# A change to a kernel

A Trainium2 kernel in Tile. Each change is traced through the code before it is run; then its result is given, and at the end why.

## The inputs

From the reference program:

~~~python
D_MODEL = 1024
BATCH = 1
SEQ = 1024
DEPTH = 1
ATT_HEADS = 8
ATT_KV_HEADS = 2
ATT_HEAD_DIM = 64
ATT_GROUP = ATT_HEADS // ATT_KV_HEADS
ATT_Q_DIM = ATT_HEADS * ATT_HEAD_DIM
ATT_KV_DIM = ATT_KV_HEADS * ATT_HEAD_DIM
WINDOW = 128
ATT_BLOCK = 128
ROPE_DIM = ATT_HEAD_DIM // 4
ROPE_THETA = 500000.0
GLA_HEADS = 4
GLA_KEY_DIM = D_MODEL // 2
GLA_VAL_DIM = D_MODEL
GLA_DK = GLA_KEY_DIM // GLA_HEADS
GLA_DV = GLA_VAL_DIM // GLA_HEADS
GLA_GATE_RANK = 16
GLA_GATE_NORM = 16.0
GLA_CHUNK = 64
N_EXPERTS = 16
EXPERT_FF = D_MODEL
CAPACITY_FACTOR = 2
PLE_DIM = 256
EPS = 1e-6
IN_SIZES = (ATT_Q_DIM, ATT_KV_DIM, ATT_KV_DIM,
            GLA_KEY_DIM, GLA_KEY_DIM, GLA_VAL_DIM, GLA_VAL_DIM,
            GLA_GATE_RANK, GLA_GATE_RANK, D_MODEL, D_MODEL)
IN_DIM = ATT_Q_DIM + 2 * ATT_KV_DIM + 2 * GLA_KEY_DIM + 2 * GLA_VAL_DIM + 2 * GLA_GATE_RANK + 2 * D_MODEL
kernel_name = "hybrid_swa_gla_ecmoe_block"
_drawn_inputs = setup_inputs
def setup_inputs(seed: int = 0) -> dict:
    key = jax.random.key(seed)
    ks = jax.random.split(key, 32)
    f32 = jnp.float32
    L, D = DEPTH, D_MODEL
    def w(k, shape, fan_in):
        return jax.random.normal(k, shape, f32) * (fan_in ** -0.5)
    def gain(k, shape):
        return 1.0 + 0.1 * jax.random.normal(k, shape, f32)
    x = jax.random.normal(ks[0], (BATCH, SEQ, D), f32)
    p = jax.random.normal(ks[1], (L, BATCH, SEQ, PLE_DIM), f32)
    offsets = jax.random.randint(ks[2], (BATCH, 1), 0, 1024, dtype=jnp.int32)
    positions = jnp.arange(SEQ, dtype=jnp.int32)[None, :] + offsets
    return {
        "x": x,
        "p": p,
        "positions": positions,
        "norm_mix": gain(ks[3], (L, D)),
        "w_in": w(ks[4], (L, D, IN_DIM), D),
        "gla_gate_up_fwd": w(ks[5], (L, GLA_GATE_RANK, GLA_KEY_DIM), GLA_GATE_RANK),
        "gla_gate_bias_fwd": 1.0 + 0.5 * jax.random.normal(ks[6], (L, GLA_KEY_DIM), f32),
        "gla_gate_up_bwd": w(ks[7], (L, GLA_GATE_RANK, GLA_KEY_DIM), GLA_GATE_RANK),
        "gla_gate_bias_bwd": 1.0 + 0.5 * jax.random.normal(ks[8], (L, GLA_KEY_DIM), f32),
        "attn_sink": 0.5 * jax.random.normal(ks[9], (L, ATT_HEADS), f32),
        "gla_norm": gain(ks[10], (L, GLA_VAL_DIM)),
        "w_branch_attn": w(ks[11], (L, ATT_Q_DIM, D), ATT_Q_DIM),
        "w_branch_gla": w(ks[12], (L, GLA_VAL_DIM, D), GLA_VAL_DIM),
        "w_out": w(ks[13], (L, D, D), D),
        "norm_ffn": gain(ks[14], (L, D)),
        "w_router": w(ks[15], (L, D, N_EXPERTS), D),
        "w_exp_gate": w(ks[16], (L, N_EXPERTS, D, EXPERT_FF), D),
        "w_exp_up": w(ks[17], (L, N_EXPERTS, D, EXPERT_FF), D),
        "w_exp_down": w(ks[18], (L, N_EXPERTS, EXPERT_FF, D), EXPERT_FF),
        "norm_ple": gain(ks[19], (L, D)),
        "w_ple_gate": w(ks[20], (L, D, D), D),
        "w_ple": w(ks[21], (L, PLE_DIM, D), PLE_DIM),
        "norm_final": gain(ks[22], (D,)),
    }
def setup_inputs(seed=0):
    import zlib
    import numpy as np
    out = dict(_drawn_inputs(seed))
    spreads = {}
    factors = {'attn_sink': 8.0, 'norm_ple': 3.221}
    for name, (base, spread) in spreads.items():
        noise = np.random.default_rng([zlib.crc32(name.encode()), seed]).standard_normal(out[name].shape)
        drawn = base * np.exp(spread * noise) if base else spread * noise
        out[name] = __import__('jax').numpy.asarray(drawn.astype(out[name].dtype))
    for name, factor in factors.items():
        out[name] = (out[name] * factor).astype(out[name].dtype)
    return out
~~~

## The kernel

This version passes the check below. Parts that the changes do not touch are left out, as marked.

~~~python
import math
from contextlib import ExitStack, contextmanager
from functools import partial
import concourse.bass as bass
import concourse.tile as tile
from concourse import mybir
from concourse._compat import with_exitstack
F32 = mybir.dt.float32
F32R = mybir.dt.float32r
BF16 = mybir.dt.bfloat16
I32 = mybir.dt.int32
U8 = mybir.dt.uint8
# ... lines 13 to 16 left out
X = mybir.AxisListType.X
T = 1024
NT = 8
D = 1024
KC = 8
EPS = 1e-6
NE = 16
# ... lines 24 to 30 left out
    def tile(self, shape, dt, behind=0, **kw):
        n = math.prod(shape[1:])
        if self.behind:
            at = behind // SIZE[dt]
            t = self.pool.tile([shape[0], n + self.behind // SIZE[dt]], dt, **kw)[:, at:at + n]
            return self.shaped(t, shape)
        per = 128 // SIZE[dt]
        if n % per == 0:
            return self.pool.tile(shape, dt, **kw)
        return self.shaped(self.pool.tile([shape[0], -(-n // per) * per], dt, **kw)[:, 0:n], shape)
# ... lines 41 to 56 left out
):
# ... lines 58 to 61 left out
    norm_ffn, w_router, w_eg, w_eu, w_ed = norm_ffn[0], w_router[0], w_eg[0], w_eu[0], w_ed[0]
    norm_ple, w_pg, w_ple = norm_ple[0], w_pg[0], w_ple[0]
    out = out[0]
    def pool(name, bufs=1, side=None, space=None, behind=0):
# ... lines 66 to 74 left out
    ctx.enter_context(tc.tile_pool(name="edge", bufs=1, side="right")).tile([128, 24], F32, name="edge")
    const = ctx.enter_context(pool("const"))
    small = ctx.enter_context(pool("small", bufs=3))
    ctx.enter_context(tc.tile_pool(name="edge_small", bufs=1)).tile([128, EDGE_SMALL], F32, name="edge_small")
    dram = ctx.enter_context(pool("dram", space=DRAM))
    ps = ctx.enter_context(pool("ps", bufs=2, space=PSUM))
    wraw = ctx.enter_context(pool("wraw", bufs=2))
    BUFS = {"mm": 2, "tr": 2, "a": 2, "b": 2}
    def bank(tag="mm"):
        return ps.tile([128, 512], F32, tag=tag, name="ps_" + tag, bufs=BUFS[tag])
    def bcast_row(ap1d, n):
        return bass.AP(tensor=ap1d.tensor, offset=ap1d.offset, ap=[[0, 128], [1, n]])
    in_order, behind = [False], [None]
    def on_pe(ins):
        if in_order[0]:
            if behind[0] is not None:
                tc.add_manual_dep(ins.ins, behind[0].name,
# ... lines 92 to 95 left out
    def matmul(*args, **kw):
        return on_pe(nc.tensor.matmul(*args, **kw))
    def turn(*args):
        return on_pe(nc.tensor.transpose(*args))
    def split(hi, lo, src, eng=nc.vector):
        return nc.scalar.copy(hi, src), eng.tensor_sub(lo, src, hi)
    def mm3(out_ps, sh, sl, mh, ml, start, stop):
        matmul(out_ps, sh, mh, start=start, stop=False)
        matmul(out_ps, sh, ml, start=False, stop=False)
        matmul(out_ps, sl, mh, start=False, stop=stop)
    def rstd_of(ssum, n, n_col=1, sp=None, eng=nc.vector):
        sp = sp or small
        shape = [128, n_col]
# ... lines 109 to 112 left out
        eng.tensor_scalar(t.bitcast(I32), v.bitcast(I32), 1, None, op0=ALU.logical_shift_right)
# ... lines 114 to 126 left out
    ident = const.tile([128, 128], F32, name="ident")
    nc.gpsimd.memset(ident, 1.0)
    nc.gpsimd.affine_select(ident, ident, pattern=[[1, 128]], compare_op=ALU.is_equal,
                            fill=0.0, base=0, channel_multiplier=-1)
# ... lines 131 to 139 left out
    gnorm, nfcol, plcol, posc = cols[:, 0:8], cols[:, 16:24], cols[:, 24:32], cols[:, 32:40]
# ... lines 141 to 152 left out
        pt = bank("a")
# ... lines 154 to 166 left out
    tok = const.tile([128, NT, 2], BF16, name="tok")
# ... lines 168 to 171 left out
    whl = ctx.enter_context(pool("whl", bufs=4, behind=256))
    def piece(loads, kc=KC, n=256, hl=None, cuts=1, eng=nc.vector, behind=0):
        raw = wraw.tile([128, kc, n], F32, tag="raw", name="raw")
        h, l = [(hl or whl).tile([128, kc, n], F32R, tag=x if hl else "hi", name=x, behind=behind)
                for x in ("wh", "wl")]
        for i in range(cuts):
            ks = slice(i * kc // cuts, (i + 1) * kc // cuts)
            for c0, ap in loads:
                nc.sync.dma_start(raw[:, ks, c0:c0 + ap.shape[1]], ap.rearrange("(c p) n -> p c n", p=128)[:, ks])
        for i in range(cuts):
            ks = slice(i * kc // cuts, (i + 1) * kc // cuts)
# ... lines 183 to 189 left out
    def proj_T(ps_ap, w, half, c0, src=None, nk=KC):
# ... lines 191 to 257 left out
        pt = bank("a")
# ... lines 259 to 275 left out
    with pool("wqp", behind=256) as wqp, pool("pro", bufs=2) as pro, pool("pro1") as pro1:
        nmix = gp.tile([128, D], F32, tag="sgr", name="nmix", bufs=2)
        ss = pro1.tile([128, NT], F32, name="ssx")
        xts = []
        def load_x(t):
            xt = pro.tile([128, D], F32, name="xt", bufs=4)
# ... lines 282 to 356 left out
    def z_proj():
        with pool("zw") as zw:
# ... lines 359 to 397 left out
            nc.vector.scalar_tensor_tensor(U[96:128], U[96:128].bitcast(F32), him[96:128], ul[96:128],
                                           op0=ALU.mult, op1=ALU.add)
    gate_proj(0, 0, new_sg)
    z_proj()
    with pool("lp") as lp:
        one = lp.tile([128, 128], F32, name="one")
        nc.gpsimd.memset(one, 1.0)
        for h in range(4):
# ... lines 406 to 409 left out
            for u in (3, 2, 1, 0):
                pp = bank("a")
# ... lines 412 to 419 left out
            for u in (3, 2, 1, 0):
                nc.vector.tensor_sub(lt[:, u], lm[:, u], lt[:, u])
                for c in range(4):
# ... lines 423 to 426 left out
                    nc.vector.tensor_tensor_scan(a, one, b, 0.0, op0=ALU.mult, op1=ALU.add)
# ... lines 428 to 436 left out
    def q_tile(t):
        pt = bank("tr")
        for c in range(4):
            turn(pt[:, c * 128:(c + 1) * 128], qts[t][:, c * 128:(c + 1) * 128], ident)
        qhl = ap2.tile([128, 2, 4, 128], F32R, name="qT")
        pt = pt.rearrange("p (c t) -> p c t", c=4)
# ... lines 443 to 448 left out
    def attn_block(b):
# ... lines 450 to 456 left out
        ks = slice(lo_b * 128, (hi_b + 1) * 128)
        n = nk * 128
        sinks = [v.rearrange("p (g c) -> p g c", g=2) for v in (sinkb, nsink)]
        for cp in range(2):
            cs = slice(2 * cp, 2 * cp + 2)
            sm = [[ap2.tile([128, 384], F32, name="sm", bufs=6) for _ in range(2)] for _ in range(2)]
            nmx = small.tile([128, 2, 2], F32, name="nmx")
            den = small.tile([128, 2, 2], F32, name="den")
            for c in range(2):
                hc = 2 * cp + c
                pss = [bank("a") for _ in range(2)]
                for g in range(2):
                    matmul(pss[g][:, 0:n], qhl[:, g, hc], kT_h[:, g, ks], start=True, stop=False)
                for g in range(2):
                    r = slice(g * 64, g * 64 + 64)
                    matmul(pss[g][:, 0:n], qhl[r, g, hc], kT_l[r, ks], start=False, stop=False)
# ... lines 473 to 477 left out
                for g in range(2):
                    nm = nmx[:, g, c:c + 1]
                    nc.vector.tensor_reduce(nm, pss[g][:, 0:n], axis=X, op=ALU.max, negate=True)
                    nc.vector.tensor_scalar(nm, nm, 0.125, sinks[1][:, g, hc:hc + 1], op0=ALU.mult, op1=ALU.min)
                    nc.scalar.activation(sm[g][c][:, 0:n], pss[g][:, 0:n], AF.Exp, bias=nm, scale=0.125,
# ... lines 483 to 489 left out
            for g in range(2):
                for c in range(2):
                    nc.vector.tensor_scalar(sm[g][c][:, 0:n], sm[g][c][:, 0:n], rd[:, g, c:c + 1],
                                            None, op0=ALU.mult)
            po = bank("b")[:, 0:256]
            for j in range(nk):
                pt = bank("tr")
                for g in range(2):
                    for c in range(2):
                        o = (g * 2 + c) * 128
                        turn(pt[:, o:o + 128], sm[g][c][:, j * 128:(j + 1) * 128], ident)
                pT = ap2.tile([128, 512], F32, name="PT", bufs=3)
                nc.scalar.copy(pT, pt)
                for g in range(2):
                    r = slice(g * 64, g * 64 + 64)
                    matmul(po[r], va[:, lo_b + j, r], pT[:, g * 256:g * 256 + 256],
                                     start=j == 0, stop=j == nk - 1)
            qs = slice((b % 4) * 128, (b % 4) * 128 + 128)
            split(ah[:, cs, qs], al[:, cs, qs], po.rearrange("p (c t) -> p c t", c=2))
    def m1_half(half, q):
        wba_v = w_ba.rearrange("(g c d) n -> g d c n", g=2, d=64)
        hs = slice(half * 512, half * 512 + 512)
        raw = wraw.tile([128, 4, 512], F32, tag="raw", name="raw")
        for g in range(2):
            nc.sync.dma_start(raw[g * 64:(g + 1) * 64], wba_v[g][:, :, q * 512:(q + 1) * 512])
        wh, wl = [whl.tile([128, 4, 512], F32R, tag="hi", name=x) for x in ("wh", "wl")]
        split(wh, wl, raw)
        for c2 in range(2):
            sg = gp.tile([128, 2, 512], F32, tag="sgr", name="sgr", bufs=2)
            rows = slice(q * 512 + c2 * 256, q * 512 + c2 * 256 + 256)
            nc.sync.dma_start(sg, sg_d[0, rows, hs].rearrange("(c p) t -> p c t", p=128))
            for c in range(2):
                pm = bank("mm")
                proj_T(pm, (wh, wl), 0, (c2 * 2 + c) * 128, src=atT[half], nk=4)
                nc.vector.scalar_tensor_tensor(sg[:, c], sg[:, c], 1.0, pm, op0=ALU.add, op1=ALU.mult)
            nc.gpsimd.dma_start(m1_d[rows, hs].rearrange("(c p) t -> p c t", p=128), sg)
    fill = {2: [lambda: gate_proj(0, 3, new_sg)], 3: [lambda: gate_proj(1, 0, new_sg)], 4: [lambda: gate_proj(1, 1, new_sg)], 5: [lambda: m1_half(0, 0)], 6: [lambda: m1_half(0, 1)]}
    q_tile(0)
    for b in range(NT):
# ... lines 529 to 531 left out
        for f in fill.get(b, ()):
# ... lines 533 to 542 left out
    def gla_head(h):
# ... lines 544 to 547 left out
        for u in range(4):
            pv = bank().rearrange("p (a n) -> p a n", a=2)
# ... lines 550 to 552 left out
            split(v_h[:, tt], v_l[:, tt], pv)
# ... lines 554 to 556 left out
        Q = {}
        def half_qk(half):
            qr = g1.tile([128, 512], F32, name="qr")
            kr = g1.tile([128, 512], F32, name="kr")
            pq = bank()
            proj_T(pq, w_qk, half, 0)
            nc.scalar.mul(qr, pq, 128.0 ** -0.5)
            pk = bank()
# ... lines 565 to 567 left out
        def quarter(u, qr, kr):
# ... lines 569 to 584 left out
            split(qf[0], qf[1], ep[:, 0])
            split(qb[0], qb[1], ep[:, 1])
            pt = bank("tr")
            for i in range(4):
                turn(pt[:, i * 128:(i + 1) * 128],
                                    en.rearrange("p d l -> p (d l)")[:, i * 128:(i + 1) * 128], ident)
# ... lines 591 to 593 left out
            split(ktk[0], ktk[1], pt4)
# ... lines 595 to 597 left out
        def state(prev, f, kv):
            w = g2.tile([128, 256], F32, name="st", bufs=2)
            if prev is None:
                nc.vector.tensor_copy(w, kv)
            else:
                nc.vector.scalar_tensor_tensor(w, prev[0], prev[1], kv, op0=ALU.mult, op1=ALU.add)
            sh = g2.tile([128, 256], F32R, name="sh", bufs=2)
            sl = g2.tile([128, 256], F32R, name="sl", bufs=2)
            nc.scalar.mul(sh, w, f)
            nc.vector.scalar_tensor_tensor(sl, w, f, sh.bitcast(F32), op0=ALU.mult, op1=ALU.subtract)
            return (w, f), (sh, sl)
        st, sp = None, None
# ... lines 610 to 617 left out
        def intra(u):
            ensure(u)
            _, _, ep, en, _ = Q[u]
            pa = bank("a").rearrange("p (d c l) -> p d c l", d=2, c=2)
# ... lines 622 to 631 left out
            split(amh, aml, am)
            AM[u] = amh, aml
        intra(3)
        for u in (3, 2, 1, 0):
            qf, qb, _, _, ktk = Q[u]
            amh, aml = AM[u]
            po = bank("b").rearrange("p (a n) -> p a n", a=2)
            for j in (1, 0):
# ... lines 640 to 642 left out
                pk = bank("a").rearrange("p (d n) -> p d n", d=2)
                if n > 0:
                    mm3(pk[:, 1], ktk[0][:, 1, j], ktk[1][:, 1, j], v_h[:, n], v_l[:, n], True, True)
# ... lines 646 to 648 left out
                    st, sp = state(st, f, pk[:, 1])
                if n < 7:
                    mm3(pk[:, 0], ktk[0][:, 0, j], ktk[1][:, 0, j], v_h[:, n], v_l[:, n], True, True)
# ... lines 652 to 654 left out
                mm3(po[:, j], amh[:, j], aml[:, j], v_h[:, n], v_l[:, n], True, old is None)
                if old is not None:
                    mm3(po[:, j], qb[0][:, ls], qb[1][:, ls], old[0], old[1], False, True)
            nc.scalar.copy(oa[:, 2 * u:2 * u + 2], po)
        w_r = piece([(0, w_in[:, C_RG + h * 256:C_RG + (h + 1) * 256])])
        w_g = gate_piece(1, 3) if h == 3 else None
        st, sp = None, None
        for n in range(1, 8):
            f = small.tile([128, 1], F32, name="ff")
            nc.vector.tensor_mul(f, egm[:, 0, n - 1:n], em[:, h, 0, n:n + 1])
            st, sp = state(st, f, kvf[:, n - 1])
            po = bank("b")
            qf = Q[n // 2][0]
            ls = slice((n % 2) * 128, (n % 2) * 128 + 128)
            mm3(po[:, 0:256], qf[0][:, ls], qf[1][:, ls], sp[0], sp[1], True, True)
            nc.vector.tensor_add(oa[:, n], po[:, 0:256], oa[:, n])
        rT = g2.tile([128, 2, T], F32, name="rT")
        for c in range(2):
            for half in range(2):
                pr = bank()
                proj_T(pr, w_r, half, c * 128)
                th = g2.tile([128, 512], F32, name="th")
                nc.scalar.activation(th, pr, AF.Tanh, scale=0.5)
                nc.vector.scalar_tensor_tensor(rT[:, c, half * 512:half * 512 + 512], th, 1.0, pr,
                                               op0=ALU.add, op1=ALU.mult)
        dst = rT if h < 3 else wraw.tile([128, 2, T], F32, tag="raw", name="raw")
        ss = small.tile([128, NT], F32, name="ss8")
        for n in range(NT):
            jk = g2.tile([128, 256], F32, tag="am", name="jk")
            nc.scalar.activation(jk, oa[:, n], AF.Square, accum_out=ss[:, n:n + 1])
        rs = rstd_of(ss, 256, NT)
        for n in range(NT):
            nc.vector.tensor_scalar(oa[:, n], oa[:, n], rs[:, n:n + 1], None, op0=ALU.mult)
        for c in range(2):
            for half in range(2):
                pt = bank("tr")
                for i in range(4):
                    turn(pt[:, i * 128:(i + 1) * 128],
                                        oa[:, half * 4 + i, c * 128:(c + 1) * 128], ident)
# ... lines 694 to 703 left out
    rawX = ctx.enter_context(pool("rawX", bufs=2))
    rawA = ctx.enter_context(pool("rawA", bufs=4))
    rawB = ctx.enter_context(pool("rawB", bufs=2))
    rawE = ctx.enter_context(pool("rawE", bufs=2))
    def slot(p, shape, dt=F32):
        return p.tile([128, *shape], dt, tag="hi" if p is whl else "raw", name="slot")
    def parts(raw, shape, pools, eng=nc.vector):
        hi, lo = [slot(p, shape, F32R) for p in pools]
        nc.scalar.copy(hi, raw)
        if eng is None:
            nc.vector.tensor_sub(lo[:, 0:2], raw[:, 0:2], hi[:, 0:2])
            nc.gpsimd.tensor_sub(lo[:, 2:4], raw[:, 2:4], hi[:, 2:4])
        else:
            eng.tensor_sub(lo, raw, hi)
        return hi, lo
    last_load = [None]
    def loaded(p, shape, ap, queue=nc.sync):
        raw = slot(p, shape)
        last_load[0] = queue.dma_start(raw, ap.rearrange("(c p) n -> p c n", p=128)).ins
        return raw
    def mpiece(w, k0, c0, rawp, pools, eng=nc.vector, gain=None, queue=nc.sync):
        raw = loaded(rawp, (4, 512), w[k0 * 128:(k0 + 4) * 128, c0:c0 + 512], queue)
        if gain is None:
            return parts(raw, (4, 512), pools, eng)
        hi, lo = [slot(p, (4, 512), F32R) for p in pools]
        for k in range(4):
            g = gain[:, k0 + k:k0 + k + 1]
            nc.scalar.mul(hi[:, k], raw[:, k], g)
            nc.vector.scalar_tensor_tensor(lo[:, k], raw[:, k], g, hi[:, k].bitcast(F32), op0=ALU.mult, op1=ALU.subtract)
        return hi, lo
    LL, AA = (whl, whl), (rawA, rawA)
    def bg_load(q, p):
        return loaded(p, (KC, 256), w_bg[:, q * 256:(q + 1) * 256])
    bg = [parts(bg_load(0, rawX), (KC, 256), LL)]
    oT = []
    for h, rp in enumerate((rawX, wraw, rawX)):
        oT.append(parts(loaded(rp, (2, T), oT_d[h * 256:(h + 1) * 256]), (2, T), AA if h < 2 else (rawB, rawB)))
    after_oT = last_load[0]
    oT.append(parts(oT_last, (2, T), (rawE, rawE)))
    with pool("sgp", bufs=2, side="right") as sgp:
        gate_proj(1, 3, lambda: [sgp.tile([128, 512], F32, name="sgh") for _ in range(2)], w_g)
    sA.close()
    rawC = ctx.enter_context(pool("rawC", bufs=4, side="right"))
    sM = ExitStack()
    mg = sM.enter_context(pool("mg", bufs=2, side="right"))
    mT = [slot(rawC, (KC, 256)) for _ in range(4)]
    for q in range(4):
        if q + 1 < 4:
            bg.append(parts(bg_load(q + 1, wraw if q == 0 else rawX), (KC, 256), LL))
        wh, wl = bg[q]
        rows = slice(q * 256, q * 256 + 256)
        sg2, m12, pms = [], [], {}
        for half in range(2):
# ... lines 757 to 759 left out
            with tc.issue_after(after_oT):
                nc.sync.dma_start(sg, sg_d[1, rows, hs].rearrange("(c p) t -> p c t", p=128))
                nc.sync.dma_start(m1, m1_d[rows, hs].rearrange("(c p) t -> p c t", p=128))
            sg2.append(sg)
            m12.append(m1)
        groups = [(half, c) for half in range(2) for c in range(2)]
        if q == 0:
            order = [(k, g) for k in range(KC) for g in groups]
        else:
            order = [(k, (half, c)) for half in range(2) for k in range(KC) for c in range(2)]
        for k, (half, c) in order:
            if k == 0:
                pms[half, c] = bank("b" if half else "mm")
            hs = slice(half * 512, half * 512 + 512)
            cs = slice(c * 128, c * 128 + 128)
            mm3(pms[half, c], wh[:, k, cs], wl[:, k, cs], oT[k // 2][0][:, k % 2, hs], oT[k // 2][1][:, k % 2, hs],
                k == 0, k == KC - 1)
            if k == KC - 1:
                sg = sg2[half][:, c]
                nc.vector.scalar_tensor_tensor(sg, sg, 1.0, pms[half, c], op0=ALU.add, op1=ALU.mult)
# ... lines 780 to 782 left out
    wo = {(0, 0): mpiece(w_out, 0, 0, wraw, LL)}
    for k, c, pl in ((1, 0, AA), (0, 1, AA), (1, 1, LL)):
        wo[k, c] = mpiece(w_out, 4 * k, 512 * c, wraw if c else rawX, pl)
    sM.close()
    TW = D + NE + 1
    h_d = dram.tile([T, D], F32, name="h_d")
    pw_d = dram.tile([T, D], F32, name="pw_d")
# ... lines 790 to 794 left out
    nffn = o2.tile([128, D], F32, name="nffn", bufs=1)
    nc.sync.dma_start(nffn, bcast_row(norm_ffn, D))
    wr = o1.tile([128, KC, 32], F32, name="wr")
    nc.vector.memset(wr, 0.0)
    nc.sync.dma_start(wr[:, :, 0:NE], w_router.rearrange("(c p) e -> p c e", p=128))
    affA = o1.tile([128, NT, NE], F32, name="affA")
    for k in range(KC):
# ... lines 802 to 809 left out
    def largest(src, dst, n):
        for r in range(n // 8):
            m8 = dst[:, 8 * r:8 * r + 8]
            nc.vector.max(m8, src)
            if r < n // 8 - 1:
                nc.vector.match_replace(out=src, in_to_replace=m8, in_values=src, imm_value=-1.0)
# ... lines 816 to 827 left out
    def joined(dst, a, b, free):
        n = a.shape[-1]
# ... lines 830 to 833 left out
    def beside(src, n, pairs):
        for a, b in pairs:
            nc.vector.tensor_copy(other[a * 32:a * 32 + 16, 0:n], src[b * 32:b * 32 + 16, 0:n])
# ... lines 837 to 849 left out
    def four_tiles():
# ... lines 851 to 854 left out
        merged(s[0:NE], other[0:NE], slice(0, NE), top)
    def two_tiles():
        s = sorted_tiles(4)
        beside(s, 128, ((0, 2),))
        s = merged(s[0:NE], other[0:NE], slice(0, NE), b2)
        merged(top[0:NE], s, slice(0, NE), top)
    def one_tile(t):
        s = sorted_tiles(t)
        beside(s, 64, ((0, 2),))
        return joined(cand[0][0:NE], s[0:NE, 0:64], other[0:NE, 0:64], top2[0:NE])
    top2 = o1.tile([128, 128], F32, name="top2")
    def msplit(t):
        hl = slot(rawB, (2, KC, 128), F32R)
        split(hl[:, 0], hl[:, 1], mT[t // 2][:, :, t % 2 * 128:t % 2 * 128 + 128])
        return hl
    def p_load(r, t0):
        nc.sync.dma_start(r, p[t0 * 128:(t0 + 4) * 128].rearrange("(c p) n -> p c n", p=128))
        return r
    def p_turned(raw, pT):
        for g in range(2):
            pt = bank("tr")
            for c in range(4):
                turn(pt[:, c * 128:(c + 1) * 128],
                                    raw[:, 2 * g + c // 2, c % 2 * 128:c % 2 * 128 + 128], ident)
            sl = slice(2 * g, 2 * g + 2)
            split(pT[:, 0, sl], pT[:, 1, sl], pt.rearrange("p (t c k) -> p t c k", t=2, c=2))
    def p_product(pw, pT, wp, i, halves=range(2)):
        for c in halves:
            cc = slice(c * 512, c * 512 + 512)
            po = bank("b")
            for k in range(2):
                mm3(po, pT[:, 0, i, k], pT[:, 1, i, k], wp[0][:, k, cc], wp[1][:, k, cc], k == 0, k == 1)
            nc.scalar.mul(pw[:, i % 2, cc], po, 0.5)
    hts, rss, logits, hl = {}, {}, {}, {0: msplit(0)}
    def w_half(t, c, between):
        tt = slice(t * 128, (t + 1) * 128)
        if c == 0:
            hts[t] = o2.tile([128, D], F32, name="ht")
            nc.sync.dma_start(hts[t], x[tt])
            if t + 1 < NT:
                hl[t + 1] = msplit(t + 1)
        ht = hts[t]
        mh, ml = hl[t][:, 0], hl[t][:, 1]
        po = bank("mm")
        for k in range(KC):
            if k in between:
                between[k]()
            w = wo[k // 4, c]
            mm3(po, mh[:, k], ml[:, k], w[0][:, k % 4], w[1][:, k % 4], k == 0, k == KC - 1)
        cc = slice(c * 512, c * 512 + 512)
        nc.vector.scalar_tensor_tensor(ht[:, cc], po, 0.5, ht[:, cc], op0=ALU.mult, op1=ALU.add)
        if c == 1:
            nc.gpsimd.dma_start(h_d[tt], ht)
            ss = small.tile([128, 1], F32, name="ss")
            junk = o2.tile([128, D], BF16, name="junk", bufs=1)
            nc.scalar.activation(junk, ht, AF.Square, accum_out=ss)
            rss[t] = rstd_of(ss, D)
    hTs = {}
    def h_turned(t):
        hT = hTs[t] = o2.tile([128, KC, 128], F32, name="hT", bufs=1)
        for g in range(2):
            pt = bank("tr")
            for c in range(4):
                turn(pt[:, c * 128:(c + 1) * 128],
                                    hts[t][:, (g * 4 + c) * 128:(g * 4 + c + 1) * 128], ident)
            nc.scalar.copy(hT[:, g * 4:g * 4 + 4], pt.rearrange("p (c t) -> p c t", c=4))
    def router(t):
        hT = hTs[t]
        pl = bank("a")
        for k in range(KC):
            g = slice(k % 4 * 32, k % 4 * 32 + 32)
            matmul(pl[g, 0:128], wr[:, k], hT[:, k], start=k < 4, stop=k >= 4)
        logits[t] = lg4 = o2.tile([128, 128], F32, name="lg4", bufs=1)
        nc.scalar.copy(lg4, pl[:, 0:128])
    def affinities(t):
        rs = rss[t]
        pa = bank("a")
        turn(pa[:, 0:128], logits[t], ident)
        lg = small.tile([128, NE], F32, name="lg")
        nc.vector.tensor_reduce(lg, pa[:, 0:128].rearrange("p (g e) -> p e g", g=4)[:, 0:NE], axis=X, op=ALU.add)
        nmx = small.tile([128, 1], F32, name="nmx1")
        nc.vector.tensor_reduce(nmx, lg, axis=X, op=ALU.max, negate=True)
        nc.vector.tensor_mul(nmx, nmx, rs)
        aff = affA[:, t]
        den = small.tile([128, 1], F32, name="den1")
        nc.scalar.activation(aff, lg, AF.Exp, bias=nmx, scale=rs, accum_out=den)
        rd = small.tile([128, 1], F32, name="rd1")
        nc.vector.reciprocal(rd, den)
        nc.vector.tensor_scalar(aff, aff, rd, None, op0=ALU.mult)
    def aff_turned(t):
        nonlocal placed
        aff, rs = affA[:, t], rss[t]
        pa = bank("a")
        turn(pa[0:NE, 0:128], aff, ident)
        n = 128 // cut[t]
        for q in range(cut[t]):
            to, by = cand[t][(group[t] + q) * 32:(group[t] + q) * 32 + NE], pa[0:NE, q * n:q * n + n]
            if q % 2 and t == NT - 1:
                nc.vector.tensor_copy(to, by)
            else:
                placed = nc.scalar.copy(to, by).ins
        xa = o2.tile([128, TW], F32, name="xa", bufs=1)
        nc.vector.tensor_mul(xa[:, 0:D], hts[t], nffn)
        nc.gpsimd.tensor_copy(xa[:, D:D + NE], aff)
        nc.gpsimd.tensor_copy(xa[:, D + NE:TW], rs)
        nc.gpsimd.dma_start(xn_d[t * 128:(t + 1) * 128], xa)
        if t == 3:
            four_tiles()
        elif t == 5:
# ... lines 964 to 970 stand in the diff
        if t:
            was = [{3: partial(h_turned, t - 1), 6: partial(router, t - 1)},
                   {1: partial(affinities, t - 1), (3 if t > 5 else 7): partial(aff_turned, t - 1)}]
# ... lines 974 to 990 stand in the diff
    p_half(0)
    for f, more in ((h_turned, (1,)), (router, (2,)), (affinities, (3, 4)), (aff_turned, (5, 6, 7))):
# ... lines 993 to 998 stand in the diff
    gtl = o1.tile([NE, 2, 128], F32, name="gtl")
    cg = o1.tile([NE, 2], F32, name="cg")
    larger(gtl[:, 0], top[0:NE], last)
    nc.vector.tensor_reduce(cg[:, 0:1], gtl[:, 0], axis=X, op=ALU.min)
    nc.vector.tensor_scalar(gtl[:, 1], gtl[:, 0], cg[:, 0:1], None, op0=ALU.is_gt)
    nc.vector.tensor_reduce(cg[:, 1:2], gtl[:, 1], axis=X, op=ALU.add)
# ... lines 1005 to 1010 stand in the diff
    tb = thr[:, 0:1].to_broadcast([128, NT, NE])
    nc.vector.tensor_tensor(msk[:, 0], affA, tb, op=ALU.is_gt)
    nc.vector.tensor_tensor(msk[:, 1], affA, tb, op=ALU.is_equal)
    pr = bank("a")
    prv = pr[:, 0:256].rearrange("p (a t e) -> p a t e", a=2, t=NT)
    matmul(pr[:, 0:256], tri, msk.rearrange("p a t e -> p (a t e)"), start=True, stop=False)
    for t in range(NT - 1):
        n = NT - 1 - t
# ... lines 1019 to 1024 stand in the diff
    nc.vector.tensor_tensor(sl0, pr[:, 0], msk[:, 0], op=ALU.mult)
    nc.vector.tensor_tensor(sl1, pr[:, 1], thr[:, 1:2].to_broadcast([128, NT, NE]), op=ALU.add)
    nc.vector.tensor_tensor(sl1, sl1, msk[:, 1], op=ALU.mult)
    nc.vector.tensor_tensor(posT, sl0, sl1, op=ALU.add)
    st = {}
    idxs = eg.tile([128, NE], I32, name="idxs", bufs=1)
    def tokens(e):
        oh = eg.tile([128, NT, 128], BF16, name="oh", bufs=1)
        nc.vector.tensor_tensor(oh, posT[:, :, e:e + 1].to_broadcast([128, NT, 128]),
# ... lines 1034 to 1040 stand in the diff
        return ins
    def gather(e):
        xg = st[e]["xg"] = eg.tile([128, TW], F32, name="xg", bufs=1)
        return nc.gpsimd.indirect_dma_start(
            out=xg, out_offset=None, in_=xn_d[:, :],
# ... lines 1046 to 1051 stand in the diff
    rawD = ctx.enter_context(pool("rawD"))
    cycle = [wraw] * 2 + [rawB] * 2 + [rawA] * 4 + [rawD] + [rawC] * 4 + [rawX] * 2
    n_pieces = [0]
    def next_pool():
        n_pieces[0] += 1
        return cycle[(n_pieces[0] - 1) % len(cycle)]
    def turned(src, th, tl, g, tag):
        pt = bank(tag)
        for c in range(4):
            turn(pt[:, c * 128:(c + 1) * 128],
                                      src[:, (g * 4 + c) * 128:(g * 4 + c + 1) * 128], ident)
        return split(th[:, g * 4:g * 4 + 4], tl[:, g * 4:g * 4 + 4], pt.rearrange("p (c t) -> p c t", c=4))
    def quarter_of(po, src, w, q):
        n = n_pieces[0]
        with tc.issue_after(gathered) if 12 <= n < 16 else ExitStack():
            raw = loaded(next_pool(), (2, D), w[q * 256:q * 256 + 256], nc.gpsimd if 12 <= n < 16 else nc.sync)
        hi, lo = [slot(rawE if n % 3 == 2 else whl, (2, D), F32R) for _ in range(2)]
        with ExitStack() as es:
            if n < 3:
                for ins in (found, placed):
                    es.enter_context(tc.issue_after(ins))
            lo_ins[0] = split(hi, lo, raw)[1].ins
        for k in range(2):
            kk = 2 * q + k
            for c in range(2):
                cc = slice(c * 512, c * 512 + 512)
                first, last = kk == 0, kk == KC - 1
                matmul(po[c], src[0][:, kk], hi[:, k, cc], start=first, stop=False)
                matmul(po[c], src[0][:, kk], lo[:, k, cc], start=False, stop=False)
                matmul(po[c], src[1][:, kk], hi[:, k, cc], start=False, stop=last)
    def hl_pair(po, name, **kw):
        return [po.tile([128, KC, 128], F32R, name=name + x, **kw) for x in ("_h", "_l")]
    n_banks, lo_ins = [0], [None]
    def two_banks():
        n_banks[0] += 1
        return [bank("mm" if n_banks[0] % 2 else "b") for _ in range(2)]
    def begin(e):
        st[e]["xt"] = hl_pair(e2, "xt")
        col = st[e]["col"] = eg.tile([128, NE + 1], F32, name="col", bufs=NE)
        for g in range(2):
            here, _ = turned(st[e]["xg"], *st[e]["xt"], g, "a")
        with tc.issue_after(here.ins):
            nc.scalar.copy(col, st[e]["xg"][:, D:TW])
    def gate(e, after):
        s = st[e]
        s["hid"] = e2.tile([128, D], F32, name="hid")
        pg = two_banks()
        for q in range(4):
            quarter_of(pg, s["xt"], w_eg[e], q)
            if q in after:
                after[q]()
        for c in range(2):
            cc = slice(c * 512, c * 512 + 512)
            nc.scalar.activation(s["hid"][:, cc], pg[c], AF.Silu, scale=s["col"][:, NE:NE + 1])
    def up(e, after):
        s = st[e]
        pu = two_banks()
        for q in range(4):
            quarter_of(pu, s["xt"], w_eu[e], q)
            if q in after:
                after[q]()
        for c in range(2):
# ... lines 1114 to 1119 stand in the diff
            turned(st[e]["hid"], *st[e]["hT"], g, "tr")
    def down(e, after):
        s = st[e]
        pd = two_banks()
        for q in range(4):
            quarter_of(pd, s["hT"], w_ed[e], q)
            if q in after:
                after[q]()
        y = e2.tile([128, D], F32, name="y")
        for c in range(2):
            nc.scalar.mul(y[:, c * 512:c * 512 + 512], pd[c], s["col"][:, e:e + 1])
        nc.gpsimd.indirect_dma_start(out=h_d[:, :], in_=y, in_offset=None, compute_op=ALU.add,
                                     out_offset=bass.IndirectOffsetOnAxis(ap=s["idx"][:, 0:1], axis=0))
    def tokens_of(e, after=None):
        if e < NE:
            with tc.issue_after(after) if after else ExitStack():
                tokens(e)
    def ahead(e):
        if e < NE:
            begin(e)
        if e + 1 < NE:
            gather(e + 1)
    def first_tokens():
        tokens_of(1, lo_ins[0])
        gather(1)
# ... lines 1145 to 1223 stand in the diff
            nc.vector.scalar_tensor_tensor(sg, sg, 1.0, pw[:, cc], op0=ALU.add, op1=ALU.mult)
# ... lines 1225 to 1242 stand in the diff
        'norm_ple', 'w_ple_gate', 'w_ple', 'norm_final']
_OUTS = [((1, 1024, 1024), 'float32')]
def kernel(**inputs):
    import numpy as _np
    import concourse.bacc as _bacc
    import concourse.tile as _tile
    from concourse import mybir as _mybir
    from concourse.bass_utils import run_bass_kernel_spmd as _run
    nc = _bacc.Bacc("TRN2", target_bir_lowering=False, num_devices=1)
    arrays, args = {}, []
    for name in _INS:
        a = _np.ascontiguousarray(inputs[name])
        arrays[f"in_{name}_dram"] = a
        args.append(nc.dram_tensor(f"in_{name}_dram", a.shape, _mybir.dt.from_np(a.dtype), kind="ExternalInput").ap())
    for i, (shape, dtype) in enumerate(_OUTS):
        dt = _mybir.dt.from_np(_np.dtype(dtype))
        args.append(nc.dram_tensor(f"out_{i}_dram", shape, dt, kind="ExternalOutput").ap())
    with _tile.TileContext(nc) as tc:
        tile_hybrid_block(tc, *args)
    r = _run(nc, [arrays], core_ids=[0])
    got = tuple(r.results[0][f"out_{i}_dram"] for i in range(len(_OUTS)))
    return got[0]
~~~

## The check

Each version is built for the chip and then run in the instruction-level simulator with its race detector on. The run must end, and the outputs must be finite and agree with the reference within bounds. A version can fail by a data race, a semaphore race, a deadlock, NaN or inf, wrong values, a read of memory that it has not written, or a refusal by the build. The simulator fills memory that was never written with NaN and refuses most reads of bytes that still belong to an earlier tile. Tile gives a tile its slot at its first write; tiles of one tag take their slots in the order in which the code first writes them, while other ready work may be reordered; a deadlock over slots is found when the kernel is built. The race detector takes semaphore waits and drains, with what follows from them, as order. Queue order serves between TensorE's matmuls and transposes, except in the row-tile case below; on another engine it does not order a compute instruction's write after an earlier compute instruction's read, whatever the distance. It also counts as data races, when nothing orders them, two engines on one PSUM bank and 32-partition quadrant, reads included; two matmuls from different row tiles of one tiling mode into one bank and quadrant; and two Pool instructions in which different Q7 cores both read or both write the same 16 partitions, the cores being counted from each operand's start partition. A wait on an engine's compute instruction covers its earlier compute instructions. Most reads of SBUF or PSUM bytes last written under another tensor's name are refused, padding included.

## Change 1, to the kernel above

~~~diff
--- before.py
+++ after.py
@@ -964,7 +964,7 @@
             two_tiles()
         elif t == 6:
             merged(top[0:NE], one_tile(6), slice(0, NE), top)
-    placed = None
+    placed, pTs = None, []
     in_order[0] = True
     for t in range(NT):
         was = [{}, {}]
@@ -974,17 +974,19 @@
         for c in range(2):
             w_half(t, c, was[c])
         if t == 2:
-            p_raw = p_load(slot(rawX, (2, 4, 256))[:, 0], 0)
+            p_raw = slot(rawX, (2, 4, 256))
+            for i in range(2):
+                p_load(p_raw[:, i], 4 * i)
             wp = parts(loaded(rawX, (2, D), w_ple), (2, D), (rawC, rawC))
-        if t == 5:
-            pT = slot(rawC, (2, 4, 2, 128), F32R)
-            p_turned(p_raw, pT)
+        if t in (4, 5):
+            pTs.append(slot(rawC, (2, 4, 2, 128), F32R))
+            p_turned(p_raw[:, t - 4], pTs[-1])
     def p_half(n):
         nonlocal pw
         i, c = n // 2, n % 2
         if n % 4 == 0:
             pw = slot(rawX, (2, D))
-        p_product(pw, pT, wp, i, (c,))
+        p_product(pw, pTs[i // 4], wp, i % 4, (c,))
         if n % 4 == 3:
             nc.scalar.dma_start(pw_d[(i - 1) * 128:(i + 1) * 128].rearrange("(c p) n -> p c n", p=128), pw)
     pw = None
@@ -993,6 +995,8 @@
         f(NT - 1)
         for n in more:
             p_half(n)
+    for n in range(8, 12):
+        p_half(n)
     last = one_tile(NT - 1)
     sO.close()
     eg = ctx.enter_context(pool("eg", bufs=2))
@@ -1005,6 +1009,7 @@
     pt = bank("a")
     for i in range(2):
         turn(pt[:, i * NE:(i + 1) * NE], cg[:, i:i + 1].to_broadcast([NE, 128]), ident[0:NE, 0:NE])
+    p_half(12)
     thr = o1.tile([128, 2, NE], F32, name="thr")
     nc.vector.tensor_copy(thr, pt[:, 0:2 * NE].rearrange("p (i e) -> p i e", i=2))
     msk = o1.tile([128, 2, NT, NE], BF16, name="msk")
@@ -1019,6 +1024,8 @@
         for a in range(2):
             matmul(prv[:, a, t + 1:NT], ones, msk[:, a, t:t + 1].to_broadcast([128, n, NE]),
                              start=False, stop=t == NT - 2 and a == 1)
+    p_half(13)
+    p_half(14)
     pr = pr[:, 0:256].rearrange("p (a t e) -> p a t e", a=2, t=NT)
     sl0 = o1.tile([128, NT, NE], F32, name="sl0")
     sl1 = o1.tile([128, NT, NE], F32, name="sl1")
@@ -1034,7 +1041,7 @@
                                 iot.unsqueeze(1).to_broadcast([128, NT, 128]), op=ALU.is_equal)
         pi = bank("a")
         for t in range(NT):
-            nc.tensor.matmul(pi[:, 0:2], oh[:, t], tok[:, t], start=t == 0, stop=t == NT - 1)
+            (nc.tensor.matmul if e else matmul)(pi[:, 0:2], oh[:, t], tok[:, t], start=t == 0, stop=t == NT - 1)
         idx = idxs[:, e:e + 1]
         ins = nc.vector.tensor_scalar(idx, pi[:, 0:1], pi[:, 1:2], None, op0=ALU.add).ins
         st[e] = dict(idx=idx)
@@ -1046,6 +1053,7 @@
             in_offset=bass.IndirectOffsetOnAxis(ap=st[e]["idx"][:, 0:1], axis=0)).ins
     found = tokens(0)
     gathered = gather(0)
+    p_half(15)
     so1.close()
     sE = ExitStack()
     e2 = sE.enter_context(pool("e2", side="right"))
@@ -1114,6 +1122,23 @@
             cc = slice(c * 512, c * 512 + 512)
             nc.vector.scalar_tensor_tensor(s["hid"][:, cc], pu[c], s["col"][:, NE:NE + 1], s["hid"][:, cc],
                                            op0=ALU.mult, op1=ALU.mult)
+    def down_half(e, c, po, after=()):
+        s = st[e]
+        cc = slice(c * 512, c * 512 + 512)
+        for k2 in range(2):
+            n = n_pieces[0]
+            raw = loaded(next_pool(), (4, 512), w_ed[e][k2 * 512:k2 * 512 + 512, cc])
+            hi, lo = [slot(rawE if n % 3 == 2 else whl, (4, 512), F32R) for _ in range(2)]
+            split(hi, lo, raw)
+            for k in range(4):
+                kk = 4 * k2 + k
+                mm3(po, s["hT"][0][:, kk], s["hT"][1][:, kk], hi[:, k], lo[:, k], kk == 0, kk == KC - 1)
+            for f in after if k2 == 0 else ():
+                f()
+        nc.scalar.mul(s["y"][:, cc], po, s["col"][:, e:e + 1])
+        nc.gpsimd.indirect_dma_start(out=h_d[:, :].rearrange("t (c n) -> (t c) n", c=2), in_=s["y"][:, cc],
+                                     in_offset=None, compute_op=ALU.add,
+                                     out_offset=bass.IndirectOffsetOnAxis(ap=idx2[:, e % 2, c:c + 1], axis=0))
     def hidden_turned(e):
         st[e]["hT"] = hl_pair(e2, "hT")
         for g in range(2):
@@ -1145,79 +1170,91 @@
         tokens_of(2)
     begin(0)
     for e in range(NE):
-        last = {1: partial(hidden_turned, e)} if e == NE - 1 else {}
         gate(e, {1: partial(hidden_turned, e - 1)} if e else {0: first_tokens})
         up(e, {1: partial(tokens_of, e + 2)} if e else {2: partial(ahead, 1)})
-        if e:
-            down(e - 1, {0: partial(ahead, e + 1), **last})
-    down(NE - 1, {})
-    in_order[0] = False
-    def next_slot(shape, dt=F32):
-        return slot(next_pool(), shape, dt)
-    cycle, n_pieces = [rawC] * 4 + [rawX] * 2 + [wraw] * 2 + [rawE] * 2 + [rawB] * 2 + [rawD], [0]
-    pws = {}
-    p_raw = p_load(next_slot((2, 4, 256))[:, 0], 4)
-    wp = parts(loaded(next_pool(), (2, D), w_ple), (2, D), (next_pool(), next_pool()))
-    pT = next_slot((2, 4, 2, 128), F32R)
-    p_turned(p_raw, pT)
-    wg = {(k, 0): mpiece(w_pg, 4 * k, 0, next_pool(), LL, gain=plcol) for k in range(2)}
-    for i in range(4):
-        if i % 2 == 0:
-            pw = next_slot((2, D))
-        p_product(pw, pT, wp, i)
-        pws[4 + i] = pw[:, i % 2]
+        if 0 < e < NE - 1:
+            down(e - 1, {0: partial(ahead, e + 1)})
+    def turned_half(ht, nT, g):
+        pt = bank("tr")
+        for c in range(4):
+            turn(pt[:, c * 128:(c + 1) * 128], ht[:, (g * 4 + c) * 128:(g * 4 + c + 1) * 128], ident)
+        split(nT[0][:, g * 4:g * 4 + 4], nT[1][:, g * 4:g * 4 + 4], pt.rearrange("p (c t) -> p c t", c=4))
+    def rows(rp, src, t, cc=slice(None), r=None):
+        r = rp.tile([128, 2, D], F32, tag="raw", name="raw") if r is None else r
+        nc.sync.dma_start(r[:, :, cc], src[t * 128:(t + 2) * 128, cc].rearrange("(c p) n -> p c n", p=128))
+        return r
+    e0, e1 = NE - 2, NE - 1
+    po = two_banks() + two_banks()
+    idx2 = eg.tile([128, 2, 2], I32, name="idx2", bufs=1)
+    for e in (e0, e1):
+        for c in range(2):
+            nc.vector.tensor_scalar(idx2[:, e % 2, c:c + 1], st[e]["idx"], 2.0, float(c), op0=ALU.mult, op1=ALU.add)
+    for e, name in ((e0, "y"), (e1, "hid")):
+        st[e]["y"] = e2.tile([128, D], F32, name=name) if e == e0 else None
+    LO, HI = slice(0, 512), slice(512, D)
+    hs_, nTs = {}, {}
+    def first_rows():
+        st[e1]["y"] = e2.tile([128, D], F32, name="hid")
+    down_half(e0, 0, po[0], (partial(hidden_turned, e1), first_rows))
+    down_half(e1, 0, po[2])
+    down_half(e0, 1, po[1])
+    def first_turn(t):
+        nT = slot(whl, (2, KC, 128), F32R)
+        nTs[t] = nT[:, 0], nT[:, 1]
+        turned_half(hs_[t], nTs[t], 0)
+    r01 = rows(rawC, h_d, 0, LO)
+    hs_.update({0: r01[:, 0], 1: r01[:, 1]})
+    down_half(e1, 1, po[3], (partial(first_turn, 0),))
+    first_turn(1)
     sE.close()
     f2 = ctx.enter_context(pool("f2", bufs=2, side="right"))
-    hs_ = {}
-    def rows(src, t, n=2):
-        r = next_pool().tile([128, 2, D], F32, tag="raw", name="raw")
-        return r, nc.sync.dma_start(r[:, 0:n], src[t * 128:(t + n) * 128].rearrange("(c p) n -> p c n", p=128)).ins
-    def keep(d, t, n, r):
-        d.update({t + i: r[:, i] for i in range(n)})
-    r, first = rows(h_d, 0, 1)
-    keep(hs_, 0, 1, r)
-    with tc.issue_after(first):
-        wg.update({(k, 1): mpiece(w_pg, 4 * k, 512, next_pool(), AA, gain=plcol) for k in range(2)})
-        keep(pws, 0, 2, rows(pw_d, 0)[0])
-        keep(hs_, 1, 2, rows(h_d, 1)[0])
-        nfin = next_pool().tile([128, 2, D], F32, tag="raw", name="raw")[:, 0]
-        nc.sync.dma_start(nfin, bcast_row(norm_final, D))
-        for t in (2, 4, 6):
-            keep(hs_, t + 1, 2 if t < 6 else 1, rows(h_d, t + 1, 2 if t < 6 else 1)[0])
-            if t == 2:
-                keep(pws, t, 2, rows(pw_d, t)[0])
+    wg = {}
+    for k in range(2):
+        for c, pl in ((0, (wraw, rawB)), (1, AA)):
+            wg[k, c] = mpiece(w_pg, 4 * k, 512 * c, rawX, pl, gain=plcol)
+    nfin = slot(rawD, (2, D))[:, 0]
+    nc.sync.dma_start(nfin, bcast_row(norm_final, D))
+    pws = {}
+    for t in (0, 2):
+        r = rows(rawX, pw_d, t)
+        pws.update({t: r[:, 0], t + 1: r[:, 1]})
+    rows(rawC, h_d, 0, HI, r01)
+    for t in (2, 4, 6):
+        r = rows(rawC, h_d, t)
+        hs_.update({t: r[:, 0], t + 1: r[:, 1]})
+        if t > 2:
+            r = rows(rawE, pw_d, t)
+            pws.update({t: r[:, 0], t + 1: r[:, 1]})
     F = {}
-    def transposed(src, th, tl, g):
-        pt = bank("tr")
-        for c in range(4):
-            turn(pt[:, c * 128:(c + 1) * 128],
-                                src[:, (g * 4 + c) * 128:(g * 4 + c + 1) * 128], ident)
-        split(th[:, g * 4:g * 4 + 4], tl[:, g * 4:g * 4 + 4], pt.rearrange("p (c t) -> p c t", c=4))
     def front(t):
         ht = hs_[t]
-        nT = hl_pair(f2, "nT")
-        for g in range(2):
-            transposed(ht, *nT, g)
+        if t not in nTs:
+            nTs[t] = hl_pair(f2, "nT")
+            turned_half(ht, nTs[t], 0)
+        turned_half(ht, nTs[t], 1)
         junk = f2.tile([128, D], BF16, name="junk", bufs=1)
         ss = small.tile([128, 1], F32, name="ssf")
         nc.scalar.activation(junk, ht, AF.Square, accum_out=ss)
         rs = rstd_of(ss, D)
         rh = small.tile([128, 1], F32, name="rsh", bufs=4)
         nc.vector.tensor_scalar(rh, rs, 0.5, None, op0=ALU.mult)
-        F[t] = ht, nT, rh
-    def ple(t):
+        F[t] = rh
+    def columns(t):
+        return [(0, 512), (512, 256), (768, 256)] if t == NT - 1 else [(0, 512), (512, 512)]
+    def product(po, t, c0, n, ks):
+        for k in ks:
+            w = wg[k // 4, c0 // 512]
+            ws = slice(c0 % 512, c0 % 512 + n)
+            mm3(po[:, 0:n], nTs[t][0][:, k], nTs[t][1][:, k], w[0][:, k % 4, ws], w[1][:, k % 4, ws],
+                k == 0, k == KC - 1)
+    def ple(t, begun=None):
         tt = slice(t * 128, (t + 1) * 128)
-        ht, nT, rh = F[t]
-        pw = pws[t]
+        ht, rh, pw = hs_[t], F[t], pws[t]
         last = t == NT - 1
-        groups = [(0, 512), (512, 256), (768, 256)] if last else [(0, 512), (512, 512)]
         ss = small.tile([128, 3], F32, name="ss3")
-        for i, (c0, n) in enumerate(groups):
-            po = bank("mm")
-            for k in range(KC):
-                w = wg[k // 4, c0 // 512]
-                ws = slice(c0 % 512, c0 % 512 + n)
-                mm3(po[:, 0:n], nT[0][:, k], nT[1][:, k], w[0][:, k % 4, ws], w[1][:, k % 4, ws], k == 0, k == KC - 1)
+        for i, (c0, n) in enumerate(columns(t)):
+            po = begun[i] if begun else bank("b" if t % 2 else "mm")
+            product(po, t, c0, n, range(4 if begun else 0, KC))
             cc = slice(c0, c0 + n)
             sg = f2.tile([128, 512], F32, name="sg3")[:, 0:n]
             nc.scalar.activation(sg, po[:, 0:n], AF.Tanh, scale=rh)
@@ -1225,18 +1262,23 @@
             nc.vector.tensor_add(ht[:, cc], ht[:, cc], sg)
             nc.scalar.activation(sg, ht[:, cc], AF.Square, accum_out=ss[:, i:i + 1])
         sm = small.tile([128, 1], F32, name="ssm")
-        nc.vector.tensor_reduce(sm, ss[:, 0:len(groups)], axis=X, op=ALU.add)
+        nc.vector.tensor_reduce(sm, ss[:, 0:len(columns(t))], axis=X, op=ALU.add)
         rs = rstd_of(sm, D)
         for c in range(2):
             cc = slice(c * 512, c * 512 + 512)
             nc.vector.scalar_tensor_tensor(ht[:, cc], ht[:, cc], rs, nfin[:, cc], op0=ALU.mult, op1=ALU.mult)
             (nc.sync if last else nc.gpsimd).dma_start(out[tt, cc], ht[:, cc])
+    begun = {}
+    for t in range(2):
+        begun[t] = [bank("b" if t else "mm") for _ in range(2)]
+        for po, (c0, n) in zip(begun[t], columns(t)):
+            product(po, t, c0, n, range(4))
     front(0)
     front(1)
     for t in range(NT):
         if t + 2 < NT:
             front(t + 2)
-        ple(t)
+        ple(t, begun.get(t))
 _INS = ['x', 'p', 'positions', 'norm_mix', 'w_in', 'gla_gate_up_fwd', 'gla_gate_bias_fwd',
         'gla_gate_up_bwd', 'gla_gate_bias_bwd', 'attn_sink', 'gla_norm', 'w_branch_attn',
         'w_branch_gla', 'w_out', 'norm_ffn', 'w_router', 'w_exp_gate', 'w_exp_up', 'w_exp_down',
~~~

### Trace

1. Hunks in order.
- `placed, pTs = None, []`: names only.
- t loop: `p_raw` is now one full rawX slot filled by two loads. `pTs` takes two rawC slots, at t=4 and t=5.
- `p_half`: now runs n=0..15, using `pTs[i // 4]`, rawX `pw` slots and bank "b". The extra calls are 8..11, 12, 13, 14 and 15.
- `tokens(0)`: its matmuls go through the ordered `matmul`.
- New `down_half`: two (4,512) pieces per half, whl or rawE splits, `mm3` into `po`, then a scatter into h_d viewed as (2T, 512) with `idx2`.
- Tail: the last two experts run in halves with four banks, `first_turn` puts nT in whl, and rows go to rawC/rawE. wg goes to wraw/rawB/rawA, and `begun` holds four banks.
- `ple`/`front`: take their banks and nT from the new places. `in_order[0] = False` is gone.

2. rawC at t=2..5. `mT` holds all four slots. wp takes two at t=2; `msplit(3)`, called inside w_half(2,0), is the last reader of mT[1], so mT[0] and mT[1] are free by then. pTs[0] at t=4 follows `msplit(5)`, the last reader of mT[2]. pTs[1] at t=5 needs mT[3], whose last reader is `msplit(7)`, written later in w_half(6,0). Does that lock? The turns fill both "tr" banks, and their splits wait for the slot. `msplit(7)` needs only mT[3] and a rawB slot, which hl[5] frees after w_half(5,1). It is independent, ready work on another tag and may go ahead of the splits. No cycle is forced here.

3. rawX around t=2. `p_raw` holds one of two slots until t=5, and the w_ple raw takes the other and frees it after `parts`. The `pw` slots come after t=5 and free in turn after their `nc.scalar.dma_start(pw_d...)`. With n=0..15 there are four `pw` tiles, each complete at `n % 4 == 3`. Rows (i-1)*128 to (i+1)*128 give i=1,3,5,7, so all of pw_d is written before `rows(rawX, pw_d, t)` reads it.

4. `idx2`: `st[e]["idx"]*2.0 + c` on integers below 2048 is exact in fp32. Row 2t+c of the (2T, 512) view is the half row of token t, so scatter addresses are right. The first write of `idx2` precedes both scatters.

5. Piece counts at the tail. gate and up give 16*8 = 128. `down` runs for e=1..14, giving 14*4 = 56, so n starts at 184. The cycle has 2+2+4+1+4+2 = 15 entries and 184 % 15 = 4, so 184..187 load into rawA, 188 into rawD and 189..191 into rawC. For hi/lo, n%3==2 selects rawE: 185, 188 and 191. whl serves 184, 186, 187, 189 and 190.

6. `st[e]["hT"]` in the tail. `hidden_turned` does `st[e]["hT"] = hl_pair(e2, "hT")`, and hl_pair calls `po.tile(..., name=name + x, **kw)` with no bufs. The pool is `pool("e2", side="right")`, with `def pool(name, bufs=1, ...)`. So hT_h and hT_l have one slot each. The forwarding lines of `pool` are left out, but the printed signature says 1. The new code agrees with it: e1's y is placed under the name "hid" rather than taking a second "y".

7. Old order: `down(e-1, {..., 1: hidden_turned(e)})` for e=15. The second hT was allocated while q=2,3 of expert 14 still read the first. That was sound: the remaining matmuls read only hT(14), then release it, then the splits write hT(15), and `down(15)` follows.

8. New order: gate(15) runs `hidden_turned(14)`, which writes hT(14). Then:
- `down_half(e0, 0, po[0], (partial(hidden_turned, e1), first_rows))`: reads hT(14), and after k2=0 allocates hT(15).
- `down_half(e1, 0, po[2])`: its `mm3` reads `st[15]["hT"]`.
- `down_half(e0, 1, po[1])`: its `mm3` reads `st[14]["hT"]` again.

Can hT(15) get its slot? The splits in `turned` are its first write. They wait for the release of hT(14), which depends on all its readers, including the matmuls of down_half(14,1). Those stand after down_half(15,0).

9. Can the scheduler move down_half(14,1) in front of down_half(15,0)? `in_order[0] = True` is set at the t loop and is no longer cleared; `on_pe` adds a manual dependency from each matmul to the one before it (the rest of that helper is left out). With it, PE order is fixed: 15's first half waits on hT(15), hT(15) waits on 14's second half, and that waits behind 15's first half. That is a cycle.

10. Does the cycle depend on that chain? Suppose PE order were free. whl has 4 slots. Piece 184 takes two and 186 takes two; 187 reuses 184's. Piece 189, the second half of down_half(14,1), needs two slots that 186 or 187 hold. Those release only after matmuls of down_half(15,0), which need hT(15). Tiles of one tag are first written in code order, so 189 cannot take slots before 186 and 187. The same wait closes by slots alone.

11. Remaining places, briefly. "hid" for e1's y: its old holder's last readers are the turns of `hidden_turned(15)`, which need no hT slot, so that one frees. After 191, rawC holds 189, r01, 190, 191, and the three later row tiles can wait for r01 at worst until ple(1), which needs only loads issued earlier. nT0 and nT1 in whl reuse slots of 189 and are never displaced. r01's HI half is loaded before `front(0)` reads the whole row. po's four banks are two "mm" and two "b", each with bufs 2, and the `begun` banks follow their release.

12. Weighing: the one-slot hT needed by both experts at once is certain on every schedule and met when slots are assigned at build. The forecast is a deadlock; the only doubt is an unseen line that gives e2 a second buffer.

Verdict before the run: it deadlocks (chance of passing: 7 in 100).

### Result

The version deadlocked.

~~~text
DeadlockException: Deadlock detected!
Tile hT_h_14254 (needed by I-14261, InstTensorCopy from kernel.py::101) is waiting for a slot of tag 'hT_h' (without tag= or offset=, a tile's tag is its name) of pool 'e2' (bufs=1); all of that tag's slots are held by hT_h_14096.
Tile slot_14353 (needed by I-14355, InstTensorCopy from kernel.py::101) is waiting for a slot of tag 'hi' of pool 'whl' (bufs=4); all of that tag's slots are held by slot_14295, slot_14296, slot_14313, slot_14314.
If the tiles on a line above must be live at the same time, raise bufs= for their tag or give some of them another tag.
  line 1302, in kernel: with _tile.TileContext(nc) as tc:
~~~

## Trying a fix

Steps 6 and 8 to 10 found it: hT_h_14254 is expert 15's, hT_h_14096 expert 14's, in the bufs=1 slot; slot_14353 is step 10's follow-on wait on whl. Expert 15 needs a separate pair: xt's is free after up(15), whereas a second hT buffer costs space.

~~~diff
--- before.py
+++ after.py
@@ -1141,5 +1141,5 @@
                                      out_offset=bass.IndirectOffsetOnAxis(ap=idx2[:, e % 2, c:c + 1], axis=0))
     def hidden_turned(e):
-        st[e]["hT"] = hl_pair(e2, "hT")
+        st[e]["hT"] = hl_pair(e2, "xt" if e == NE - 1 else "hT")
         for g in range(2):
             turned(st[e]["hid"], *st[e]["hT"], g, "tr")
~~~

Expert 15's pair now waits only for the matmuls of gate(15) and up(15), which stand earlier in PE order; no later begin writes xt. Shape and dtype match, so no space is added. Expert 14's pair stays until its second half ends, and the whl slots then free. The tail behind the deadlock has not been simulated: the half-row scatter view, h_d ordering and the banks in begun may hide another fault. Chance of passing: 84 in 100.

The patched version passed the check.

The pass confirms that moving expert 15's pair to `xt` ends the deadlock; the patched version was not run on a chip. It cures the fault for the check and gives up neither the half order nor an overlap. "waits only for the matmuls" is too narrow: `begin`'s `split` also reads `xt_h`. "follow-on" is wrong too: in step 10 that wait is an arm of the cycle. The `whl` slots that piece 189 waits for come free with the matmuls of expert 15's first half, so before expert 14's second half ends and not after it. A second `hT` buffer is another place, untested for space.

## Why change 1 failed

The rule comes from the message and the code: a tag with one slot cannot serve two tiles when the last reader of the first must wait for work that reads the second. Before the change `down` ran expert 14 as one call. Its remaining matmuls needed only expert 14's pair, so that pair was released without waiting on expert 15's, although `hidden_turned` for expert 15 already stood inside that call.

On a chip. The build stops while the instructions are being ordered, so no program exists and nothing reaches a chip.

The trace in hindsight. Steps 6, 8 and 10 decided it, and the message settles step 6's open doubt about the size of pool `e2`. Step 9 leans on the rest of `on_pe`, which is left out; step 10 closes the same wait without it. One count in step 4 is false: "The first write of `idx2` precedes both scatters". `down_half` is called four times, so there are four scatters, and all follow the writes. Step 1 says that rows go to rawC/rawE; the `pw_d` rows of t=0 and t=2 go to rawX, as step 3 has it. Step 11's bound for rawC is false too: the slots of 189, 190 and 191 come free after their splits and serve the three later row tiles, which need not wait for r01. A wait of the t=2 rows until `ple(1)` would not be harmless under the PE order of step 9, since `front(2)` reads those rows and stands before `ple(1)`.

To carry over. When a change interleaves two passes that used to run one after the other, count the tiles of each tag now live at once against its `bufs`, and check whether the first tile's last reader is placed after work that needs the second and cannot be moved ahead of it.
